# A change to a kernel

A Trainium2 kernel in raw Bass. Each change is traced through the code before it is run; then its result is given, and at the end why.

## The inputs

From the reference program:

~~~python
D_MODEL = 1024
BATCH = 1
SEQ = 128
DEPTH = 2
DEC_BATCH = 1
DEC_SEQ = 1024
PAST_LEN = 128
GRID_W = 64
N_MIXERS = 3
N_SC = len(range(0, DEPTH, N_MIXERS))
N_MLA = len(range(1, DEPTH, N_MIXERS))
N_HY = len(range(2, DEPTH, N_MIXERS))
D_FF = 4 * D_MODEL
MOD_CHUNKS = 6
EPS = 1e-6
N_HEADS = 16
QK_NOPE = 64
ROPE_DIM = 32
AXIS_ROPE = ROPE_DIM // 2
QK_DIM = QK_NOPE + ROPE_DIM
V_DIM = 64
Q_RANK = 384
KV_RANK = 256
ROPE_THETA = 10000.0
Q_BLOCK = 128
HY_EMB = 33
HY_BANDS = (HY_EMB - 1) // 2
HY_ORDER = 64
HY_TARGET = 1e-2
HY_FAST = 0.3
HY_SLOW = 1.5
kernel_name = 'hybrid_conv_mla_hyena_diffusion_step'
F32 = jnp.float32
~~~

The reference program's inputs, by name, type and shape:

~~~text
x_prompt: float32 [1, 128, 1024]
x_sample: float32 [1, 1024, 1024]
cache_ckv: float32 [1, 1, 128, 256]
cache_kpe: float32 [1, 1, 128, 32]
c: float32 [1, 1024]
c_ctx: float32 [1024]
norm1_g: float32 [2, 1024]
norm2_g: float32 [2, 1024]
mod_w: float32 [2, 1024, 6144]
mod_b: float32 [2, 6144]
mlp_w1: float32 [2, 1024, 4096]
mlp_w2: float32 [2, 4096, 1024]
sc_w_in: float32 [1, 1024, 3072]
sc_conv_w: float32 [1, 3, 1024]
sc_conv_b: float32 [1, 1024]
sc_w_out: float32 [1, 1024, 1024]
mla_w_dq: float32 [1, 1024, 384]
mla_q_norm_g: float32 [1, 384]
mla_w_uq: float32 [1, 384, 1536]
mla_w_dkv: float32 [1, 1024, 288]
mla_kv_norm_g: float32 [1, 256]
mla_w_ukv: float32 [1, 256, 2048]
mla_qn_g: float32 [1, 96]
mla_kn_g: float32 [1, 96]
mla_w_o: float32 [1, 1024, 1024]
hy_w_in: float32 [0, 1024, 3072]
hy_conv_w: float32 [0, 3, 3072]
hy_conv_b: float32 [0, 3072]
hy_f_w0: float32 [0, 33, 64]
hy_f_b0: float32 [0, 64]
hy_f_w1: float32 [0, 64, 64]
hy_f_b1: float32 [0, 64]
hy_f_w2: float32 [0, 64, 64]
hy_f_b2: float32 [0, 64]
hy_f_w3: float32 [0, 64, 2048]
hy_sin_freq: float32 [0, 64]
hy_bias: float32 [0, 1024]
hy_w_out: float32 [0, 1024, 1024]
~~~

## The kernel

This version passes the check below. Parts that the changes do not touch are left out, as marked.

~~~python
from contextlib import ExitStack
import concourse.bass as bass
from concourse import mybir
from concourse.alu_op_type import AluOpType as ALU
ACT = mybir.ActivationFunctionType
AX_X = mybir.AxisListType.X
F32 = mybir.dt.float32
F32R = mybir.dt.float32r
ds = bass.ds
P = 128
D = 1024
KT = D // P
NS, NP = 1024, 128
N = NS + NP
NT = N // P
TB = 384
BANK = 512
# ... lines 18 to 24 left out
HEADS, NOPE, ROPE, QK, VD = 16, 64, 32, 96, 64
# ... lines 26 to 28 left out
KTILES = KEYS // P
# ... lines 30 to 36 left out
STEPS = 19
STEP = [(k, q * 512, 512, q) for q in range(2) for k in (0, 1, 2, 3, 4, 5, 6, 7, CACHE_K)] + [(PROMPT_K, NS, NP, 2)]
PR = 3
# ... lines 40 to 79 left out
U_V, U_TURN, U_QK, U_MAX = 3, 6, 8, 1
U_PAIR = U_V + U_TURN + U_QK + U_MAX + U_TURN + U_MAX
# ... lines 82 to 87 left out
class Place:
    def __init__(self, **at):
        self.at, self.step, self.i = dict(at), {}, None
    def enter(self, i, **step):
        self.i, self.step, self.entered = i, step, dict(self.at)
    def leave(self, turns):
        for k, n in self.step.items():
            assert self.at[k] - self.entered[k] == n, (k, self.at[k] - self.entered[k], n)
            self.at[k] = self.entered[k] + n * turns
        for k in self.at:
            assert k in self.step or self.at[k] == self.entered[k], k
        self.i, self.step = None, {}
    def count(self, key, back=0, f=lambda n: n):
        n = self.at[key] - back
        v = f(n)
        if self.i is None or not self.step.get(key):
            return v
        return self.i * (f(n + self.step[key]) - v) + v
def build(nc, T, outs):
    y_prompt, y_sample, new_ckv, new_kpe = outs
    with ExitStack() as ctx:
        def sem(name):
            return ctx.enter_context(nc.semaphore(name))
# ... lines 111 to 113 left out
        def new(name, shape, dt=F32):
            words = 1
            for n in shape[1:]:
                words *= n
            t = at(name, shape, dt, cursor[0])
            cursor[0] += (words * 4 + 31) // 32 * 32
            return t
# ... lines 121 to 123 left out
        eps = new("eps", [P, 1])
# ... lines 125 to 130 left out
        rstd = new("rstd", [P, N])
        rot_cos, rot_sin, rot_a, rot_b = (
            at(f"rot{k}", [P, NT, ROPE], F32, cursor[0] - N * 4 + k * NT * ROPE * 4) for k in range(4))
        kpe = new("kpe", [P, KTILES, ROPE])
        kpe_rot = new("kpe_rot", [P, KTILES, ROPE])
        kpe_sq = new("kpe_sq", [P, KTILES])
        g_q = new("g_q", [P, QK])
        g_k = new("g_k", [P, QK])
# ... lines 139 to 166 left out
        TW = N + 4
        tmp = [new(f"tmp{s}", [P, TW]) for s in range(4)]
# ... lines 169 to 171 left out
        q_tok = new("q_tok", [P, NT, 2, QK])
        k_tok = new("k_tok", [P, KTILES, 2, QK])
        v_hi = new("v_hi", [P, KTILES, 3 * VD], F32R)
        v_lo = new("v_lo", [P, KTILES, 3 * VD], F32R)
# ... lines 176 to 178 left out
        kT_lo = [new(f"kT_lo{s}", [QROWS, KEYS], F32R) for s in range(2)]
        p32, p_lo, p_hi = [], [], []
        for s in range(PR):
# ... lines 182 to 188 stand in the diff
        row_max = new("row_max", [P, NT])
        assert cursor[0] <= TOP, (cursor[0], TOP)
        ps = nc.alloc_psum_tensor("ps", [P, 8 * BANK], F32)
        def bank(k, n=BANK):
            return ps[:, k * BANK:k * BANK + n]
        def stage_ps(s):
            return ps[:, 3 * (s % 2) * BANK:3 * (s % 2 + 1) * BANK].rearrange("p (t n) -> p t n", t=3)[:, :, 0:TB]
        def parts(s, tile):
            v = stage_ps(s)
# ... lines 198 to 200 left out
        def cols3(tile):
            return tile.rearrange("p (t n) -> p t n", t=3)
        def unit_ps(k):
            return (7, 0, 1, 2)[k % 4] * BANK
# ... lines 205 to 214 left out
        stage_free = sem("stage_free")
# ... lines 216 to 219 left out
        turn_out = sem("turn_out")
        cond_act = sem("cond_act")
        cond_ready = sem("cond_ready")
# ... lines 223 to 229 stand in the diff
        h_lo_done = sem("h_lo_done")
        relu_done = sem("relu_done")
        hid_hi_done = sem("hid_hi_done")
# ... lines 233 to 239 left out
        unit_done = sem("unit_done")
        unit_hi = sem("unit_hi")
        unit_free = sem("unit_free")
# ... lines 243 to 257 stand in the diff
        x_dram = nc.dram_tensor("x_spill", [P, KT, N], F32, kind="Internal").ap()
        def rows(ap):
            return ap.rearrange("(k p) n -> p k n", p=P)
# ... lines 261 to 269 left out
        def _(sp):
            L = Place(b=0, m=FIRST_MODS)
            def load(*pieces):
# ... lines 273 to 277 left out
                for off, kt, n, src in pieces:
                    dst = w_raw[s][:, off:off + kt * n].rearrange("p (k n) -> p k n", k=kt)
                    sp.dma_start(dst, src).then_inc(w_loaded[s], 16)
                L.at["b"] += 1
            def load_mod(l, col):
                s = L.at["m"] % 2
                src = mod_v[l][:, :, ds(col, P)]
                sp.lower_ap_dma(src)
                if L.i is not None or L.at["m"] >= FIRST_MODS + 2:
                    sp.wait_ge(mod_mm, L.count("m", 1))
                sp.dma_start(mod_raw[s][:, :].rearrange("p (k n) -> p k n", k=KT), src).then_inc(m_loaded[s], 16)
                L.at["m"] += 1
            sp.dma_start(vec_in[0:2 * MODS, 0, :], T["mod_b"].rearrange("l (m p) -> (l m) p", p=P)).then_inc(vec_loaded, 16)
            for name, src in (("norm1_g", T["norm1_g"].rearrange("l (m p) -> (l m) p", p=P)),
# ... lines 292 to 299 left out
                sp.dma_start(vec_in[a:z, 1, :], src).then_inc(vec_loaded, 16)
# ... lines 301 to 311 left out
            sp.dma_start(kpe[:, CACHE_K, :], T["cache_kpe"][0, 0]).then_inc(gains_in, 16)
            sp.dma_start(g_q[:, :], T["mla_qn_g"].to_broadcast([P, QK])).then_inc(gains_in, 16)
            sp.dma_start(g_k[:, :], T["mla_kn_g"].to_broadcast([P, QK])).then_inc(gains_in, 16)
# ... lines 315 to 343 left out
            if LAYERS > 1:
# ... lines 345 to 360 left out
                sp.wait_ge(o_free, 2 + 3 * HEADS)
# ... lines 362 to 374 left out
        def _(pool):
            L = Place(b=0)
            A = Place(j=0)
            pool.memset(ones[:, :], 1.0).then_inc(stage_free, 1)
            pool.memset(eps[:, :], EPS).then_inc(stage_free, 1)
# ... lines 380 to 385 left out
            def split_pairs(n):
                with pool.Fori(0, n) as i:
                    L.enter(i, b=2)
# ... lines 389 to 391 left out
            def p_low(head, j):
                n = NP if j == STEPS - 1 else BANK
                s = (head * STEPS + j) % PR
# ... lines 395 to 399 left out
            if LAYERS > 1:
                pool.wait_ge(h_lo_done, 4 * KT + QT + CT)
                pool.wait_ge(x_spilled, 16)
                done = {}
                for part, value, signal in ((v_hi[:, :, VD:2 * VD], 1.0, p_free), (v_lo[:, :, VD:2 * VD], 0.0, p_free),
                                            (qT_lo[0][QK:QROWS, :], 0.0, p_free),
                                            (kT_lo[0][QK:QROWS, :], 0.0, o_free), (kT_lo[1][QK:QROWS, :], 0.0, o_free),
                                            (kT_hi[0][QK:QROWS, :], 1.0, arena_ready),
                                            (kT_hi[1][QK:QROWS, :], 1.0, arena_ready),
                                            (qT_lo[1][QK:QROWS, :], 0.0, arena_ready)):
                    pool.memset(part.bitcast(F32), value).then_inc(signal, 1)
                    done[signal.name] = done.get(signal.name, 0) + 1
# ... lines 412 to 415 left out
                with pool.Fori(0, PAIRS - 1) as p:
                    L.enter(p, b=2)
                    A.enter(p, j=2 * STEPS)
                    for head in range(2):
                        for j in range(STEPS):
# ... lines 421 to 425 left out
                for head in range(2):
                    for j in range(STEPS):
                        p_low(head, j)
                split_lo()
                split_pairs((B_END - B_WO - 2) // 2)
        @block.scalar
# ... lines 432 to 438 stand in the diff
                act.wait_ge(w_loaded[s], L.count("b", 0, raw_loaded))
                if B_ATT <= b - 2 < B_WO:
                    act.wait_ge(unit_done, L.count("b", 2, attention_released))
# ... lines 442 to 444 left out
                L.at["b"] += 1
            def rms(src, n, width):
                for j in range(n):
# ... lines 448 to 461 stand in the diff
                shift = layer * MODS + 3 * which * KT
                for j in range(KT):
                    act.wait_ge(t_done, C["t"] + 1)
                    for a, z, c in SEGS:
                        ins = act.activation(h_hi[:, j, a:z], tmp[j % 2][:, a:z], ACT.Identity,
                                             bias=mod[:, shift + j, c:c + 1])
                    ins.then_inc(h_hi_done, 1)
                    C["t"] += 1
            def split_rows(src):
                for j in range(KT):
                    act.activation(h_hi[:, j, :], src[:, j, :], ACT.Copy).then_inc(h_hi_done, 1)
            def out_blocks(apart=False):
# ... lines 474 to 480 left out
                with act.Fori(0, n) as i:
                    L.enter(i, b=2, s=2)
                    two()
                    L.leave(n)
            def chunk(last=False):
                for k in range(2 * HT):
                    if not (last and k == 2 * HT - 1):
                        split_hi()
                    if k < HT:
                        act.wait_ge(stage_done, L.count("s", 1))
                        act.activation(cols3(tmp[0][:, 0:N]), stage_ps(L.at["s"]), ACT.Relu).then_inc(relu_done, 1)
                        L.at["s"] += 1
                        act.wait_ge(stage_free, L.count("s"))
                        act.activation(hid_hi[:, k, :], tmp[1][:, 0:N], ACT.Copy).then_inc(hid_hi_done, 1)
# ... lines 495 to 497 left out
            def mlp(last=False):
                n = CHUNKS - 1 if last else CHUNKS
                with act.Fori(0, n) as c:
                    L.enter(c, b=2 * HT, s=3 * HT, hid=HT)
# ... lines 502 to 506 left out
            for k, name in enumerate(("c", "c_ctx")):
                a, z = VEC[name]
                ins = act.activation(cond_tmp[:, :, k], vec[:, a:z], ACT.Exp, scale=-1.0)
# ... lines 510 to 513 left out
            def in_blocks():
                for k in range(6):
                    split_hi()
                    if k % 3 == 0:
                        act.wait_ge(stage_done, L.count("s", 1))
                        act.wait_ge(stage_free, L.count("s"))
                        act.activation(cols3(tmp[0][:, 0:N]), stage_ps(L.at["s"]), ACT.Copy).then_inc(stage_free, 1)
                    L.at["s"] += 1
            with act.Fori(0, KT // 2) as i:
                L.enter(i, b=6, s=6)
                in_blocks()
                L.leave(KT // 2)
            act.wait_ge(stage_free, L.at["s"])
# ... lines 527 to 530 left out
            if LAYERS > 1:
                norm(1, 0)
                for k in range(QT + CT + 1):
                    split_hi(block_words(L.at["b"]))
                    L.at["s"] += 1
                    if k == 0:
                        act.wait_ge(h_lo_done, 4 * KT)
                        act.dma_start(x_dram, x[:, :, :]).then_inc(x_spilled, 16)
                act.wait_ge(stage_free, L.at["s"])
# ... lines 540 to 551 left out
                act.dma_start(new_kpe[0, 0], kpe[:, PROMPT_K, :]).then_inc(new_stored, 16)
# ... lines 553 to 556 left out
                def v_units(k):
                    for a, z in groups(KTILES, 4):
                        b0 = unit_ps(k)
                        unit_high(v_cols(v_hi, a, z), ps[:, b0:b0 + (z - a) * 2 * VD].rearrange(
                            "p (t h n) -> p t h n", h=2, n=VD))
                        k += 1
                def turn_units(k, s):
                    for dst, tiles in ((qT_hi[s], NT), (kT_hi[s], KTILES)):
                        for a, z in groups(tiles, 4):
                            b0 = unit_ps(k)
                            unit_high(dst[0:QK, a * P:z * P], ps[0:QK, b0:b0 + (z - a) * P])
# ... lines 568 to 576 stand in the diff
                    pos = head * STEPS + j
                    s = pos % PR
                    act.wait_ge(s_mm, A.count("j", -1))
                    act.wait_ge(p_free, A.count("j", -2 if pos < 2 else -1))
                    act.activation(p32[s][:, 0:n], bank(3 + pos % 2, n), ACT.Exp, scale=SCALE).then_inc(p_exp, 1)
# ... lines 582 to 598 stand in the diff
                            step(head, j)
                            if head == 0 and j == 1:
                                v_units(0)
                                turn_units(U_V, 1)
                                if not last:
                                    A.at["u"] += U_QK
                            if head == 0 and j == STEPS - 1:
                                A.at["u"] += U_MAX
                            if head == 1 and j == TURN_AT + 2 and not last:
                                turn_units(U_V + U_TURN + U_QK + U_MAX, 0)
# ... lines 609 to 620 stand in the diff
                turn_units(U_QK, 0)
                split_hi(block_words(B_ATT))
# ... lines 623 to 629 stand in the diff
                pair(True)
                act.wait_ge(o_free, 2 + 3 * HEADS)
                split_rows(o32)
# ... lines 633 to 636 left out
        def _(pe):
            L = Place(b=0, s=2, m=0, hid=0)
            C = dict(turn=0, acc=0, h=0)
# ... lines 640 to 645 left out
            def stage(w0, tiles, src, ready=None):
                s, slot = L.at["s"], L.at["b"] % 2
                pe.wait_ge(stage_free, L.count("s", 1))
                v = stage_ps(s)
                for k in range(tiles):
# ... lines 651 to 653 left out
                    ins = three([(v[:, t, :], t) for t in range(3)], k, k == 0, k == tiles - 1,
                                [w_hi[slot][:, w:w + P], w_lo[slot][:, w:w + P]],
                                [lambda t, r=r: r[:, k, t * TB:(t + 1) * TB] for r in src])
# ... lines 657 to 664 left out
            def h_ready(base):
                return lambda k: pe.wait_ge(h_lo_done, base + k + 1)
# ... lines 667 to 679 left out
            def turn(pieces, out_free):
                b = 6 + C["turn"] % 2
                if out_free > 0:
                    pe.wait_ge(turn_out, out_free)
                for k, (src, rows_) in enumerate(pieces):
                    ins = pe.transpose(ps[:, b * BANK + k * P:b * BANK + k * P + rows_], src, ident[0:rows_, 0:rows_])
                ins.then_inc(turn_mm, 1)
                C["turn"] += 1
            def sum_squares(n):
                s = L.at["s"]
                C["acc"] += n - 1
                pe.wait_ge(acc_done, C["acc"])
                pe.wait_ge(stage_free, s - 1)
# ... lines 693 to 724 left out
            pe.wait_ge(turn_out, C["turn"])
            for m in range(FIRST_MODS):
                mod_tile(mod_first[:, m % MOD_SLOTS, :], mf_loaded[m % MOD_SLOTS], 16 * (m // MOD_SLOTS + 1))
            pe.wait_ge(stage_free, 2)
# ... lines 729 to 749 left out
            if LAYERS > 1:
# ... lines 751 to 757 left out
                pe.wait_ge(stage_free, L.at["s"])
# ... lines 759 to 766 left out
                pe.wait_ge(h_lo_done, C["h"])
                pe.wait_ge(stage_free, L.at["s"])
# ... lines 769 to 842 left out
                def values(head, j):
                    pos = head * STEPS + j
                    kt, q0, n, qb = STEP[j]
                    g = head * 3 + qb
                    first, last = j in (0, 9, 18), j in (8, 17, 18)
                    if first:
                        pe.wait_ge(o_free, A.count("g", -1))
                    pe.wait_ge(p_lo_done, A.count("j", -1))
                    ins = three([(bank(5 + g % 2, n), 0)], 0, first, last,
                                [r[:, kt, head * VD:head * VD + P] for r in (v_hi, v_lo)],
                                [lambda _, r=r: r[pos % PR][:, 0:n] for r in (p_hi, p_lo)])
                    ins.then_inc(p_free, 1)
# ... lines 855 to 857 left out
                def pair(last):
                    for head in range(2):
# ... lines 860 to 862 left out
                        if head == 0:
                            weights()
                            kv_units(0, 1, 0)
                            turn_units(U_V, 1)
                            if not last:
                                qk_units(U_V + U_TURN)
                                A.at["tok"] += 1
                            pe.wait_ge(unit_free, A.count("u", (0 if last else U_QK) + U_TURN))
                        for j in range(STEPS):
                            if j + 2 < STEPS:
                                scores(head, j + 2)
                            values(head, j)
                            if head == 0:
                                if 2 <= j < 2 + NT:
                                    max_tile(1, j - 2)
                                if j == 13:
                                    max_unit(U_V + U_TURN + U_QK)
                            elif not last:
                                k = U_V + U_TURN + U_QK + U_MAX
# ... lines 882 to 885 left out
                                if j == STEPS - 1:
                                    max_unit(k + U_TURN)
# ... lines 888 to 892 left out
                max_unit(U_QK + U_TURN)
                with pe.Fori(0, PAIRS - 1) as p:
                    L.enter(p, b=2)
                    A.enter(p, j=2 * STEPS, u=U_PAIR, g=6, m=2 * NT, tok=1)
# ... lines 897 to 903 left out
            pe.wait_ge(stage_free, L.at["s"])
            for t in range(NT):
                for g in range(2):
                    turn([(x[:, 4 * g + k, t * P:(t + 1) * P], P) for k in range(4)], C["turn"] - 1)
            assert C["turn"] == TURNS, C["turn"]
        @block.vector
# ... lines 910 to 916 stand in the diff
                dve.wait_ge(dve_self, S.count("n"))
            def mod_out(index):
                dve.wait_ge(mod_mm, L.count("m", -1))
                b = 6 + L.at["m"] % 2
                dve.tensor_scalar(mod[:, ds(index, 1), :].rearrange("p a c -> p (a c)"), bank(b, 2),
                                  mod_bias[:, ds(index, 1)], None, ALU.add).then_inc(mod_done, 1)
                L.at["m"] += 1
            def turn_out_(outs):
                b = 6 + C["turn"] % 2
                dve.wait_ge(turn_mm, C["turn"] + 1)
                ins = outs(b * BANK)
                ins.then_inc(turn_out, 1)
                C["turn"] += 1
            def add_squares(n):
                for j in range(1, n):
# ... lines 932 to 940 stand in the diff
                dve.wait_ge(mod_done, scale + KT)
                g0 = VEC["norm1_g" if which == 0 else "norm2_g"][0] + layer * KT
                gv = vec[:, g0:g0 + KT].unsqueeze(2).to_broadcast([P, KT, 2])
# ... lines 944 to 955 stand in the diff
                    ins.then_inc(t_done, 1)
                    C["t"] += 1
                scaled(0)
                for j in range(KT):
# ... lines 960 to 964 left out
                    for a, z, c in SEGS:
                        ins = dve.scalar_tensor_tensor(h_lo[:, j, a:z], tmp[j % 2][:, a:z],
                                                       mod[:, shift + j, c:c + 1], h_hi[:, j, a:z].bitcast(F32),
                                                       ALU.add, ALU.subtract)
                    ins.then_inc(h_lo_done, 1)
            def low_rows(dst, src, hi, n):
                for j in range(n):
                    C["h"] += 1
                    dve.wait_ge(h_hi_done, C["h"])
                    dve.tensor_tensor(dst[:, j, :], src[:, j, :], hi[:, j, :].bitcast(F32),
                                      ALU.subtract).then_inc(h_lo_done, 1)
            def residual(j, gate):
                dve.wait_ge(stage_done, L.count("s", 1))
                dve.wait_ge(stage_free, L.count("s"))
                tile = x[:, ds(j, 1), :].rearrange("p a n -> p (a n)")
                for v, xt, c in parts(L.at["s"], tile):
                    ins = dve.scalar_tensor_tensor(xt, v, mod[:, ds(gate, 1), c:c + 1].rearrange("p a c -> p (a c)"), xt,
                                                   ALU.mult, ALU.add)
                ins.then_inc(stage_free, 1)
                L.at["s"] += 1
            def out_blocks(layer, mods):
                with dve.Fori(0, KT // 2) as i:
                    L.enter(i, s=2, m=2 if mods else 0)
# ... lines 988 to 992 left out
            def mlp(layer, mods):
                gate = layer * MODS + 5 * KT
                with dve.Fori(0, CHUNKS) as c:
                    L.enter(c, s=3 * HT, hid=HT, m=6 if mods else 0)
                    for k in range(2 * HT):
                        if k < HT:
                            dve.wait_ge(stage_done, L.count("s", 1))
                            dve.wait_ge(relu_done, L.count("hid", -1))
                            if k == 0:
                                dve.wait_ge(stage_free, L.count("s"))
                            else:
                                dve.wait_ge(hid_lo_done, L.count("hid"))
                            dve.scalar_tensor_tensor(cols3(tmp[1][:, 0:N]), stage_ps(L.at["s"]), 0.0,
                                                     cols3(tmp[0][:, 0:N]), ALU.max, ALU.mult).then_inc(stage_free, 1)
                            L.at["s"] += 1
                            dve.wait_ge(stage_free, L.count("s"))
                            dve.wait_ge(hid_hi_done, L.count("hid", -1))
                            dve.tensor_tensor(hid_lo[:, k, :], tmp[1][:, 0:N], hid_hi[:, k, :].bitcast(F32),
# ... lines 1011 to 1028 left out
            for t in range(NT):
                for g in range(2):
                    turn_out_(lambda b: dve.tensor_copy(x[:, 4 * g:4 * g + 4, t * P:(t + 1) * P],
                                                        ps[:, b:b + 4 * P].rearrange("p (k n) -> p k n", k=4)))
# ... lines 1033 to 1035 left out
            pad = tmp[1]
            dve.wait_ge(h_lo_done, C["h"])
            for c in (0, NS + 1, NS + 2, N + 3):
                ins = dve.memset(pad[:, c:c + 1], 0.0)
            own(ins)
            taps, bias0 = VEC["conv_w"][0], VEC["conv_b"][0]
            W2 = N + 2
            with dve.Fori(0, KT // 2) as i:
                L.enter(i, s=6, m=6)
                S.enter(i, n=6)
                for f in range(2):
# ... lines 1047 to 1049 left out
                    dve.wait_ge(stage_free, L.count("s"))
                    dst = [pad[:, 1:1 + 2 * TB].rearrange("p (t n) -> p t n", t=2),
                           pad[:, 1 + 2 * TB:1 + NS], pad[:, NS + 3:N + 3]]
                    for o, (v, g, _) in zip(dst, parts(L.at["s"], tmp[0])):
                        ins = dve.tensor_tensor(o, v, g, ALU.mult)
                    ins.then_inc(stage_free, 1)
                    L.at["s"] += 1
                    mod_out(i * 6 + (FIRST_MODS + 3 * f + 1))
                    dve.wait_ge(stage_free, L.count("s"))
                    col = [vec[:, ds(i * 2 + (taps + w * KT + f), 1)] for w in range(3)]
                    own(dve.tensor_scalar(tmp[2][:, 0:W2], pad[:, 0:W2], col[0],
                                          vec[:, ds(i * 2 + (bias0 + f), 1)], ALU.mult, ALU.add))
                    for w in (1, 2):
                        own(dve.scalar_tensor_tensor(tmp[2][:, 0:W2], pad[:, w:w + W2], col[w], tmp[2][:, 0:W2],
                                                     ALU.mult, ALU.add))
                    dve.wait_ge(stage_done, L.count("s", 1))
                    out = v32[:, ds(i * 2 + f, 1), :].rearrange("p a n -> p (a n)")
                    cv = [tmp[2][:, 0:2 * TB].rearrange("p (t n) -> p t n", t=2), tmp[2][:, 2 * TB:NS],
                          tmp[2][:, NS + 2:W2]]
                    for c, (v, o, _) in zip(cv, parts(L.at["s"], out)):
                        ins = dve.tensor_tensor(o, v, c, ALU.mult)
                    ins.then_inc(stage_free, 1)
                    L.at["s"] += 1
                    mod_out(i * 6 + (FIRST_MODS + 3 * f + 2))
                S.leave(KT // 2)
# ... lines 1075 to 1079 left out
            if LAYERS > 1:
                norm(1, 0)
                for dst in [ql[:, j, :] for j in range(QT)] + [ckv[:, j, 0:N] for j in range(CT)] + [kpe_t[:, :]]:
                    dve.wait_ge(stage_done, L.at["s"] - 1)
                    dve.tensor_copy(cols3(dst), stage_ps(L.at["s"])).then_inc(stage_free, 1)
                    L.at["s"] += 1
                turn_out_(lambda b: dve.tensor_copy(ckv[:, :, N:KEYS], ps[:, b:b + CT * P].rearrange(
                    "p (k n) -> p k n", k=CT)))
                for a, z in groups(NT, 4):
                    turn_out_(lambda b: dve.tensor_copy(kpe[:, a:z, :], ps[:, b:b + (z - a) * P].rearrange(
# ... lines 1090 to 1098 stand in the diff
                        C["t"] += 1
                    dve.wait_ge(t_done, C["t"])
                    low_rows(lo, t, hi, n)
                latent_norm(ql, QT, N, VEC["q_norm_g"][0], ql_hi, ql_lo)
                latent_norm(ckv, CT, KEYS, VEC["kv_norm_g"][0], ckv_hi, ckv_lo)
                turn_out_(lambda b: dve.tensor_copy(ckv_out[:, :], ps[:, b:b + KVR]))
                dve.wait_ge(gains_in, 16 * 4)
                dve.wait_ge(turn_out, C["turn"])
                def halves(ap):
                    return ap.rearrange("p t (a s d) -> p t a s d", a=2, s=2)
                def gains(g, tiles):
                    return g[:, NOPE:QK].unsqueeze(1).to_broadcast([P, tiles, ROPE])
                dve.tensor_tensor(rot_cos[:, :, :], trig[:, 0, :, :], gains(g_q, NT), ALU.mult)
                for s in range(2):
                    ins = dve.tensor_tensor(halves(rot_sin[:, :, :])[:, :, :, s, :], halves(trig[:, 1, :, :])[:, :, :, s, :],
                                            halves(gains(g_q, NT))[:, :, :, 1 - s, :], ALU.mult)
                dve.tensor_tensor(g_qk[:, :], g_q[:, 0:NOPE], g_k[:, 0:NOPE], ALU.mult)
                own(dve.tensor_tensor(kpe_rot[:, :, :], kpe[:, :, :], gains(g_k, KTILES), ALU.mult))
                dve.tensor_tensor(rot_a[:, :, :], kpe_rot[:, 0:NT, :], trig[:, 0, :, :], ALU.mult)
                for s in range(2):
                    ins = dve.tensor_tensor(halves(rot_b[:, :, :])[:, :, :, s, :],
                                            halves(kpe_rot[:, 0:NT, :])[:, :, :, 1 - s, :],
                                            halves(trig[:, 1, :, :])[:, :, :, s, :], ALU.mult)
                own(ins)
                own(dve.tensor_tensor(kpe_rot[:, 0:NT, :], rot_a[:, :, :], rot_b[:, :, :], ALU.add))
# ... lines 1124 to 1130 stand in the diff
                A = Place(j=0, u=0, g=0, m=0, r=0)
                def unit_out(ins):
                    ins.then_inc(unit_free, 1)
                    A.at["u"] += 1
                def unit_low(out, in_, hi):
                    A.at["hi"] += 1
                    dve.wait_ge(unit_hi, A.count("hi"))
                    unit_out(dve.tensor_tensor(out, in_, hi.bitcast(F32), ALU.subtract))
                A.at["hi"] = 0
                def v_units(k):
                    for a, z in groups(KTILES, 4):
                        b0 = unit_ps(k)
                        unit_low(v_cols(v_lo, a, z), ps[:, b0:b0 + (z - a) * 2 * VD].rearrange(
                            "p (t h n) -> p t h n", h=2, n=VD), v_cols(v_hi, a, z))
                        k += 1
                def turn_units(k, s):
                    for hi, lo, tiles in ((qT_hi[s], qT_lo[s], NT), (kT_hi[s], kT_lo[s], KTILES)):
                        for a, z in groups(tiles, 4):
                            b0 = unit_ps(k)
                            unit_low(lo[0:QK, a * P:z * P], ps[0:QK, b0:b0 + (z - a) * P], hi[0:QK, a * P:z * P])
                            k += 1
                def qk_units(k):
                    for a, z in groups(NT, 2):
                        dve.wait_ge(unit_done, A.count("u", -1))
                        b0 = unit_ps(k)
                        unit_out(dve.tensor_copy(q_tok[:, a:z, :, :].rearrange("p t h n -> p (t h n)"),
                                                 ps[:, b0:b0 + (z - a) * 2 * QK]))
                        k += 1
                    for a, z in groups(KTILES, 4):
                        dve.wait_ge(unit_done, A.count("u", -1))
                        b0 = unit_ps(k)
                        unit_out(dve.tensor_copy(k_tok[:, a:z, :, 0:NOPE], ps[:, b0:b0 + (z - a) * 2 * NOPE].rearrange(
                            "p (t h n) -> p t h n", h=2, n=NOPE)))
                        k += 1
                def squares(lo, hi):
                    for i in range(lo, min(hi, 2 * NT + 2 * KTILES)):
                        if i < 2 * NT:
                            row = q_tok[:, i // 2, i % 2, :]
# ... lines 1169 to 1175 stand in the diff
                    squares(4 * NT, 2 * NT + 2 * KTILES)
                    k = ssq[:, 2 * NT:].rearrange("p (t h) -> p t h", h=2)
                    dve.tensor_tensor(k, k, kpe_sq[:, :].unsqueeze(2).to_broadcast([P, KTILES, 2]),
                                      ALU.add).then_inc(ssq_done, 1)
                def rotate_and_scale():
                    for h in range(2):
                        qr = q_tok[:, :, h, NOPE:QK]
                        dve.tensor_tensor(rot_a[:, :, :], qr, rot_cos[:, :, :], ALU.mult)
                        for s in range(2):
                            ins = dve.tensor_tensor(halves(rot_b[:, :, :])[:, :, :, s, :], halves(qr)[:, :, :, 1 - s, :],
                                                    halves(rot_sin[:, :, :])[:, :, :, s, :], ALU.mult)
                        own(ins)
                        own(dve.tensor_tensor(qr, rot_a[:, :, :], rot_b[:, :, :], ALU.add))
# ... lines 1189 to 1195 stand in the diff
                    dve.tensor_tensor(kn, kn, rk.unsqueeze(2).to_broadcast([P, 2 * KTILES, NOPE]), ALU.mult)
                    rk2 = rk.rearrange("p (t h) -> p t h", h=2)
                    for h in range(2):
                        ins = dve.tensor_tensor(k_tok[:, :, h, NOPE:QK], kpe_rot[:, :, :],
                                                rk2[:, :, h].unsqueeze(2).to_broadcast([P, KTILES, ROPE]), ALU.mult)
                    ins.then_inc(tok_ready, 1)
                def max_out(t):
                    n = NP if t == NT - 1 else NS + P
                    dve.wait_ge(max_mm, A.count("m", -1))
                    dve.tensor_reduce(row_max[:, t:t + 1], ps[:, 0:n], AX_X, ALU.max).then_inc(max_free, 1)
                    A.at["m"] += 1
                def max_rows(k, s):
                    dve.wait_ge(unit_done, A.count("u", -1))
                    b0 = unit_ps(k)
                    unit_out(dve.scalar_tensor_tensor(
                        qT_hi[s][QK:QROWS, :].rearrange("r (t n) -> r t n", n=P),
                        ps[0:NT, b0:b0 + P].unsqueeze(1).to_broadcast([NT, NT, P]), -1.0,
                        ident[0:NT, 0:NT].unsqueeze(2).to_broadcast([NT, NT, P]), ALU.mult, ALU.mult))
# ... lines 1214 to 1224 stand in the diff
                    turn_units(U_V, 1)
                    if not last:
                        qk_units(U_V + U_TURN)
# ... lines 1228 to 1234 left out
                    max_rows(U_V + U_TURN + U_QK, 1)
# ... lines 1236 to 1240 left out
                    if not last:
                        turn_units(U_V + U_TURN + U_QK + U_MAX, 0)
# ... lines 1243 to 1246 left out
                    else:
                        output(1, 0, p)
                    if not last:
# ... lines 1250 to 1255 stand in the diff
                    squares(4 * t, 4 * t + 4)
                squares_end()
                rotate_and_scale()
                turn_units(U_QK, 0)
                for t in range(NT):
# ... lines 1261 to 1268 stand in the diff
                pair(True, PAIRS - 1)
                dve.wait_ge(o_free, 2 + 3 * HEADS)
                low_rows(h_lo, o32, h_hi, KT)
# ... lines 1272 to 1275 left out
            dve.wait_ge(stage_free, L.at["s"])
            for t in range(NT):
                for g in range(2):
                    turn_out_(lambda b: dve.tensor_copy(y_out[:, t, 4 * g * P:4 * (g + 1) * P], ps[:, b:b + 4 * P]))
# ... lines 1280 to 1283 left out
def constants():
# ... lines 1285 to 1287 left out
    inv = np.power(theta, -np.arange(0, axis, 2, dtype=np.float32) / np.float32(axis)).astype(np.float32)
    trig = np.zeros((P, 2, NT, ROPE), np.float32)
    trig[:, 0] = 1.0
    for a, where in enumerate((pos // grid_w, pos % grid_w)):
        angle = where.astype(np.float32)[:, None] * inv[None]
        for s in range(2):
            cols = slice(a * axis + s * axis // 2, a * axis + (s + 1) * axis // 2)
# ... lines 1295 to 1300 left out
_OUTS = [((1, NP, D), "float32"), ((1, NS, D), "float32"), ((1, 1, NP, KVR), "float32"), ((1, 1, NP, ROPE), "float32")]
# ... lines 1302 to 1318 left out
~~~

## The check

Each version is built for the chip and then run in the instruction-level simulator with its race detector on. The run must end, and the outputs must be finite and agree with the reference within bounds. A version can fail by a data race, a semaphore race, a deadlock, NaN or inf, wrong values, a read of memory that it has not written, or a refusal by the build. The simulator fills memory that was never written with NaN and refuses most reads of bytes that still belong to an earlier tile. The race detector takes semaphore waits and drains, with what follows from them, as order. Queue order serves between TensorE's matmuls and transposes, except in the row-tile case below; on another engine it does not order a compute instruction's write after an earlier compute instruction's read, whatever the distance. It also counts as data races, when nothing orders them, two engines on one PSUM bank and 32-partition quadrant, reads included; two matmuls from different row tiles of one tiling mode into one bank and quadrant; and two Pool instructions in which different Q7 cores both read or both write the same 16 partitions, the cores being counted from each operand's start partition. A wait on an engine's compute instruction covers its earlier compute instructions. Most reads of SBUF or PSUM bytes last written under another tensor's name are refused, padding included.

## Change 1, to the kernel above

~~~diff
--- before.py
+++ after.py
@@ -182,7 +182,7 @@
             p32.append(new(f"p32_{s}", [P, BANK]))
             p_lo.append(at(f"p_lo{s}", [P, BANK], F32R, cursor[0] - BANK * 4))
             p_hi.append(new(f"p_hi{s}", [P, BANK], F32R))
-        inv = [new(f"inv{s}", [P, BANK]) for s in range(2)]
+        inv = new("inv", [P, BANK])
         junk = new("junk", [P, 4, QK])
         ssq = new("ssq", [P, 2 * NT + 2 * KTILES])
         r_tok = new("r_tok", [P, 2 * NT + 2 * KTILES])
@@ -223,7 +223,6 @@
         gain_done = sem("gain_done")
         sq_done = sem("sq_done")
         acc_done = sem("acc_done")
-        rstd_done = sem("rstd_done")
         dve_self = sem("dve_self")
         t_done = sem("t_done")
         h_hi_done = sem("h_hi_done")
@@ -243,15 +242,13 @@
         max_mm = sem("max_mm")
         max_free = sem("max_free")
         ssq_done = sem("ssq_done")
-        r_log = sem("r_log")
-        r_done = sem("r_done")
+        r_root = sem("r_root")
         tok_ready = sem("tok_ready")
         s_mm = sem("s_mm")
         p_exp = sem("p_exp")
         p_hi_done = sem("p_hi_done")
         p_lo_done = sem("p_lo_done")
         p_free = sem("p_free")
-        inv_log = sem("inv_log")
         inv_done = sem("inv_done")
         o_free = sem("o_free")
         pads_ready = sem("pads_ready")
@@ -432,7 +429,7 @@
         def _(act):
             L = Place(b=0, s=2, hid=0)
             C = dict(sq=0, acc=0, t=0, h=0)
-            A = Place(j=0, u=0, g=0, r=0)
+            A = Place(j=0, u=0, r=0)
             def split_hi(words=WSLOT):
                 b = L.at["b"]
                 s = b % 2
@@ -448,14 +445,11 @@
                     before = C["acc"] + (max(j - 2, 1) if j >= 2 else 0)
                     if before:
                         act.wait_ge(acc_done, before)
-                    act.activation(tmp[j % 2][:, 0:N], src(j), ACT.Square).then_inc(sq_done, 1)
+                    act.activation(tmp[j % 2][:, 0:N], src(j), ACT.Square, scale=width ** -0.5).then_inc(sq_done, 1)
                 C["acc"] += n - 1
                 act.wait_ge(stage_done, L.at["s"] - 1)
-                act.activation(cols3(rstd[:, :]), stage_ps(L.at["s"]), ACT.Ln, bias=eps[:, 0:1],
-                               scale=1.0 / width).then_inc(stage_free, 1)
+                act.activation(cols3(rstd[:, :]), stage_ps(L.at["s"]), ACT.Sqrt, bias=eps[:, 0:1]).then_inc(stage_free, 1)
                 L.at["s"] += 1
-                act.wait_ge(stage_free, L.at["s"])
-                act.activation(rstd[:, :], rstd[:, :], ACT.Exp, scale=-0.5).then_inc(rstd_done, 1)
             def norm(layer, which):
                 act.wait_ge(stage_free, L.at["s"])
                 rms(lambda j: x[:, j, :], KT, D)
@@ -568,9 +562,7 @@
                             k += 1
                 def token_rstd():
                     act.wait_ge(ssq_done, A.count("r", -1))
-                    act.activation(r_tok[:, :], ssq[:, :], ACT.Ln, bias=eps[:, 0:1], scale=1.0 / QK).then_inc(r_log, 1)
-                    act.wait_ge(r_log, A.count("r", -1))
-                    act.activation(r_tok[:, :], r_tok[:, :], ACT.Exp, scale=-0.5).then_inc(r_done, 1)
+                    act.activation(r_tok[:, :], ssq[:, :], ACT.Sqrt, bias=eps[:, 0:1]).then_inc(r_root, 1)
                     A.at["r"] += 1
                 def step(head, j):
                     n = NP if j == STEPS - 1 else BANK
@@ -582,17 +574,6 @@
                     act.wait_ge(p_exp, A.count("j", -1))
                     act.activation(p_hi[s][:, 0:n], p32[s][:, 0:n], ACT.Copy).then_inc(p_hi_done, 1)
                     A.at["j"] += 1
-                def inverse(head, qb, behind):
-                    n = NP if qb == 2 else BANK
-                    g = head * 3 + qb
-                    to, of = (slice(0, VD), slice(VD, P)) if head == 0 else (slice(VD, P), slice(0, VD))
-                    act.wait_ge(p_free, A.count("j", behind - PR))
-                    act.wait_ge(o_free, A.count("g", -1))
-                    pv = ps[of, (5 + g % 2) * BANK:(5 + g % 2) * BANK + n]
-                    act.activation(inv[g % 2][to, 0:n], pv, ACT.Ln).then_inc(inv_log, 1)
-                    act.wait_ge(inv_log, A.count("g", -1))
-                    act.activation(inv[g % 2][to, 0:n], inv[g % 2][to, 0:n], ACT.Exp, scale=-1.0).then_inc(inv_done, 1)
-                    A.at["g"] += 1
                 def pair(last):
                     for head in range(2):
                         for j in range(STEPS):
@@ -609,12 +590,8 @@
                                 A.at["u"] += U_MAX
                             if j == SPLIT_AT and not last:
                                 split_hi(block_words(B_ATT + 1) if head == 0 else WSLOT)
-                            if j == 12:
-                                inverse(head, 0, 4)
                             if head == 0 and j == 15 and not last:
                                 token_rstd()
-                        inverse(head, 1, 1)
-                        inverse(head, 2, 0)
                 split_hi(block_words(B_ATT + 1))
                 A.at["u"] += U_QK
                 token_rstd()
@@ -623,7 +600,7 @@
                 A.at["u"] += U_MAX
                 with act.Fori(0, PAIRS - 1) as p:
                     L.enter(p, b=2)
-                    A.enter(p, j=2 * STEPS, u=U_PAIR, g=6, r=1)
+                    A.enter(p, j=2 * STEPS, u=U_PAIR, r=1)
                     pair(False)
                     A.leave(PAIRS - 1)
                     L.leave(PAIRS - 1)
@@ -910,7 +887,7 @@
         def _(dve):
             L = Place(b=0, s=2, m=0, hid=0)
             S = Place(n=0)
-            C = dict(turn=0, sq=0, t=0, h=0, rstd=0)
+            C = dict(turn=0, sq=0, t=0, h=0, acc=0)
             def own(ins):
                 ins.then_inc(dve_self, 1)
                 S.at["n"] += 1
@@ -932,9 +909,13 @@
                     dve.wait_ge(sq_done, C["sq"] + j + 1)
                     a = tmp[0] if j == 1 else tmp[2]
                     dve.tensor_tensor(tmp[2][:, 0:N], a[:, 0:N], tmp[j % 2][:, 0:N], ALU.add).then_inc(acc_done, 1)
-                    C["acc"] = C.get("acc", 0) + 1
+                    C["acc"] += 1
                     dve.wait_ge(acc_done, C["acc"])
                 C["sq"] += n
+            def root():
+                L.at["s"] += 1
+                dve.wait_ge(stage_free, L.at["s"])
+                own(dve.reciprocal(rstd[:, :], rstd[:, :]))
             def norm(layer, which):
                 n = 2 * layer + which
                 scale = layer * MODS + (3 * which + 1) * KT
@@ -944,12 +925,11 @@
                 own(dve.scalar_tensor_tensor(gain[:, n, :, :], mod[:, scale:scale + KT, :], 1.0, gv,
                                              ALU.add, ALU.mult))
                 add_squares(KT)
-                C["rstd"] += 1
-                dve.wait_ge(rstd_done, C["rstd"])
-                L.at["s"] += 1
+                root()
                 shift = layer * MODS + 3 * which * KT
                 def scaled(j):
-                    dve.wait_ge(h_lo_done, C["h"]) if C["h"] else None
+                    if C["h"]:
+                        dve.wait_ge(h_lo_done, C["h"])
                     for a, z, c in SEGS:
                         ins = dve.scalar_tensor_tensor(tmp[j % 2][:, a:z], x[:, j, a:z], gain[:, n, j, c:c + 1],
                                                        rstd[:, a:z], ALU.mult, ALU.mult)
@@ -1090,9 +1070,7 @@
                         "p (k n) -> p k n", k=z - a)[:, :, P - ROPE:P]))
                 def latent_norm(t, n, cols, g0, hi, lo):
                     add_squares(n)
-                    C["rstd"] += 1
-                    dve.wait_ge(rstd_done, C["rstd"])
-                    L.at["s"] += 1
+                    root()
                     for j in range(n):
                         dve.scalar_tensor_tensor(t[:, j, 0:N], t[:, j, 0:N], vec[:, g0 + j:g0 + j + 1], rstd[:, :],
                                                  ALU.mult, ALU.mult).then_inc(t_done, 1)
@@ -1124,7 +1102,7 @@
                 dve.wait_ge(arena_ready, 3)
                 for t in range(KTILES):
                     ins = dve.tensor_tensor_reduce(junk[:, :, :].rearrange("p a n -> p (a n)")[:, t * ROPE:(t + 1) * ROPE],
-                                                   kpe[:, t, :], kpe[:, t, :], 1.0, 0.0, ALU.mult,
+                                                   kpe[:, t, :], kpe[:, t, :], 1.0 / QK, 0.0, ALU.mult,
                                                    ALU.add, kpe_sq[:, t:t + 1])
                 own(ins)
                 dve.wait_ge(new_stored, 32)
@@ -1169,7 +1147,7 @@
                         else:
                             row = k_tok[:, (i - 2 * NT) // 2, i % 2, 0:NOPE]
                         n = QK if i < 2 * NT else NOPE
-                        ins = dve.tensor_tensor_reduce(junk[:, i - lo, 0:n], row, row, 1.0, 0.0, ALU.mult, ALU.add,
+                        ins = dve.tensor_tensor_reduce(junk[:, i - lo, 0:n], row, row, 1.0 / QK, 0.0, ALU.mult, ALU.add,
                                                        ssq[:, i:i + 1])
                     own(ins)
                 def squares_end():
@@ -1189,7 +1167,8 @@
                     kn = k_tok[:, :, :, 0:NOPE].rearrange("p t h n -> p (t h) n")
                     own(dve.tensor_tensor(kn, kn, g_qk[:, :].unsqueeze(1).to_broadcast([P, 2 * KTILES, NOPE]), ALU.mult))
                     A.at["r"] += 1
-                    dve.wait_ge(r_done, A.count("r"))
+                    dve.wait_ge(r_root, A.count("r"))
+                    own(dve.reciprocal(r_tok[:, :], r_tok[:, :]))
                     q = q_tok[:, :, :, :].rearrange("p t h n -> p (t h) n")
                     dve.tensor_tensor(q, q, r_tok[:, 0:2 * NT].unsqueeze(2).to_broadcast([P, 2 * NT, QK]), ALU.mult)
                     rk = r_tok[:, 2 * NT:]
@@ -1214,11 +1193,14 @@
                 def output(head, qb, p):
                     g = head * 3 + qb
                     n = NP if qb == 2 else BANK
-                    r = slice(head * VD, head * VD + VD)
+                    r, sums = (slice(h * VD, h * VD + VD) for h in (head, 1 - head))
+                    dve.wait_ge(p_free, A.count("j", -(PR + head * STEPS + (9, 18, 19)[qb])))
+                    dve.wait_ge(o_free, A.count("g", -2))
+                    dve.reciprocal(inv[r, 0:n], ps[sums, (5 + g % 2) * BANK:(5 + g % 2) * BANK + n]).then_inc(inv_done, 1)
                     A.at["g"] += 1
                     dve.wait_ge(inv_done, A.count("g"))
                     o = o32[r, ds(p, 1), qb * BANK:qb * BANK + n].rearrange("p a n -> p (a n)")
-                    dve.tensor_tensor(o, ps[r, (5 + g % 2) * BANK:(5 + g % 2) * BANK + n], inv[g % 2][r, 0:n],
+                    dve.tensor_tensor(o, ps[r, (5 + g % 2) * BANK:(5 + g % 2) * BANK + n], inv[r, 0:n],
                                       ALU.mult).then_inc(o_free, 1)
                 def pair(last, p):
                     v_units(0)
@@ -1250,6 +1232,7 @@
                         max_rows(U_V + U_TURN + U_QK + U_MAX + U_TURN, 0)
                     output(1, 1, p)
                     output(1, 2, p)
+                    A.at["j"] += 2 * STEPS
                 qk_units(0)
                 dve.wait_ge(unit_free, A.count("u"))
                 for t in range(NT):
@@ -1261,8 +1244,8 @@
                     max_out(t)
                 max_rows(U_QK + U_TURN, 0)
                 with dve.Fori(0, PAIRS - 1) as p:
-                    A.enter(p, u=U_PAIR, g=6, m=2 * NT, r=1, hi=U_V + 2 * U_TURN)
-                    S.enter(p, n=NT + 6)
+                    A.enter(p, u=U_PAIR, g=6, m=2 * NT, r=1, j=2 * STEPS, hi=U_V + 2 * U_TURN)
+                    S.enter(p, n=NT + 7)
                     pair(False, p)
                     S.leave(PAIRS - 1)
                     A.leave(PAIRS - 1)
~~~

### Trace

1. The diff, in order.
- `inv`: two [P, BANK] tiles become one.
- Semaphores: `rstd_done`, `r_log`, `r_done` and `inv_log` go; `r_root` comes.
- ACT `A` loses key `g`, also in `A.enter`.
- ACT `rms`: Square gets `scale=width ** -0.5`; Ln, wait and Exp become one Sqrt into `rstd`, incrementing `stage_free`.
- ACT `token_rstd`: one Sqrt, `ssq` to `r_tok`, incrementing `r_root`.
- ACT `inverse` and its three calls go.
- DVE `C` gets `acc=0`; new `root()` waits on `stage_free` and inverts `rstd` in place; it is used in `norm` and `latent_norm`.
- DVE squares take factor `1.0 / QK`, for `kpe_sq` and `ssq`.
- `rotate_and_scale` inverts `r_tok` in place after `r_root`.
- `output` waits on `p_free` and `o_free`, then reads the PSUM sums with a reciprocal into `inv`.
- `pair` adds `A.at["j"] += 2 * STEPS`; the loop gets `j=2 * STEPS` and `n=NT + 7`.

2. Arithmetic of `rms`. ACTIVATE computes func(scale*in + bias), so Square gives x²/width. The column sum is then the mean, and Sqrt(mean + eps) followed by a reciprocal is what exp(-0.5 ln(mean + eps)) gave. Mean + eps is positive. For tokens, `kpe_sq` and the per-row sums both carry 1/96, and `squares_end` adds them, so `ssq` holds the mean over 96. The passing call had 1.0 and 0.0 in those two places; with op1 add, a first constant of 1.0 used as a seed would have added 1, so it is a multiplier. The Trainium skill does not say how this instruction treats it. Values agree on that reading.

3. Does `root()` wait for the right increment? `stage_free` starts with two Pool memsets, and `s` starts at 2 on ACT and DVE. First norm: `root` raises DVE's `s` to 3 and waits for 3. Two increments are the memsets, the third is the Sqrt. The removed ACT line `act.wait_ge(stage_free, L.at["s"])` used the same number. `L.at["s"] += 1` stood at the same place in both callers, so later stage numbers are unchanged. Could a later stage supply the increment? After a norm, the next stage needs h, which needs `rstd`. After the `ql` norm, the next sum needs `acc_done` from DVE's next `add_squares`, later in DVE's program. Neither can overtake.

4. Hazards on `rstd`. The reciprocal goes through `own`, whose printed last line is `dve.wait_ge(dve_self, S.count("n"))`, so the reads that follow see finished data. That matters, since the Trainium skill warns that a same-engine read after write on VectorE goes stale without a semaphore. Could ACT's Sqrt for `ckv` overwrite `rstd` while DVE scales `ql`? Sqrt waits `stage_done`, the PE sum waits `acc_done`, and DVE issues those adds only after `dve.wait_ge(t_done, C["t"])` for `ql`. Ordered. The `rot` tiles share these bytes and are written after both latent norms; the later norm writes `rstd` afresh before reading it.

5. Waits lost with `rstd_done`. It also told DVE that PE had read `tmp[2]` before the next `add_squares` writes it. `stage_free` now covers that: Sqrt follows `stage_done`, which follows the PE read. On ACT, the work after the Sqrt in `norm` waits for `t_done`, which depends on the reciprocal.

6. `r_tok`. First trip: DVE raises `r` to 1 and waits `r_root` >= 1; the Sqrt made it 1. In the loop trip p the outside call has left r at 1, giving p + 2, matching ACT's count. The reciprocal is under `own`, and the multiplies come after. ACT's next write waits for the next `ssq_done`, issued by DVE after all `r_tok` reads; a wait on an engine's compute instruction covers its earlier compute instructions. Next `ssq` writes follow `r_root`, hence ACT's read. Own count: one extra per non-last pair, and NT + 6 becomes NT + 7, so the assert in `leave` holds.

7. `output` counts. `p_free` starts at three from Pool. DVE's target is j + 3 + head*19 + (9, 18, 19). Trip 0, head 0, qb 0: 12, the three memsets plus values 0 to 8; `last` is at j = 8. qb 1: 21, values to 17. qb 2: 22. Head 1: 31, 40, 41. Trip p adds 38p; the last pair starts at `at["j"]` = 38*(PAIRS-1) after `leave`. The removed ACT waits gave the same targets: after step 12, 13 - (4 - 3) = 12; after step 18, 19 + 2 = 21 and 19 + 3 = 22. Since `A.at["j"]` moves only after `output(1, 2, p)`, the base is steady.

8. One `inv` instead of two: is reuse ordered? `o_free` starts at two, and output g waits for g + 2, so outputs 0 to g - 1 are complete, reads of `inv` included. g = 0 waits for 2, the memsets; trip p adds 6p. `inv_done` is waited at g + 1 before the multiply. Each output writes `inv[r, 0:n]` and reads exactly that, so no unwritten or foreign bytes are touched.

9. Rows and legality. Head 0 uses columns 0 to 127 of `v_hi`: values, then ones, so sums are on rows 64 to 127; r = 0:64, sums = 64:128. Head 1 takes columns 64 to 191, giving the reverse. The slices match. The reciprocal has one PSUM input and an SBUF output at another start quadrant; `max_rows` already moves PSUM rows 0 up to SBUF row QK on DVE. The multiply has one PSUM and one SBUF input with equal starts, so the two-SBUF-input hazard does not arise.

10. PSUM bank 5 + g%2. PE's group g must be complete: step 7. PE's next writer of that bank, group g + 2, waits `o_free` >= g + 3, so output g is done, and its multiply follows the reciprocal through `inv_done`. Group g + 1 uses the other bank, scores use banks 3 and 4, units 7, 0, 1, 2. ACT no longer touches 5 and 6 here.

11. ACT's lost waits in `inverse`. Did something lean on the final `p_free` wait? In the next pair `v_units(0)` overwrites `v_hi` after step pos 1, whose wait is j + 2 with j = 38p + 1, that is 38p + 3: every value matmul of the old pair. Covered. `turn_units(U_V, 1)` overwrites tiles read by old head 1 scores, all covered by `s_mm`. DVE's `v_lo` writes follow its own wait of 41 + 38p. The tail waits for `o_free` 50.

12. Deadlock. DVE's old `inv_done` wait needed the same PE values plus ACT having reached its inverses. The new wait needs only the values and DVE's own earlier output, at the same program places. No edge is added towards ACT. Lines 1228 to 1246 are partly left out, but the calls in them are unchanged.

13. Space falls by 2 KiB per partition. ACT now needs Exp and Sqrt, in different table sets; the Trainium skill says the compiler back end places the loads, so the cost is time only.

14. Weighing: no fault was found. The riskiest new access is the reciprocal of the PSUM sums into the single `inv`; `dve.wait_ge(o_free, A.count("g", -2))` closes its reuse and the `p_free` wait closes its read. What remains is the meaning of the reduce's scale and any leftover name in unprinted lines. The forecast is a pass.

Verdict before the run: it passes the check (chance of passing: 88 in 100).

### Result

The version passed the check.

## Why change 1 passed

A near version failed with a data race:

~~~text
RaceCondition: Single-core race (core 0)
WRITE(inv_123) without proper synchronization with prior op READ(inv_123) which is DVE instruction #899, but this WRITE is only synchronized with DVE instructions through #898.
Prior Instruction I-8186 : DVE TensorTensor out=[dt.float32@o32_85_set:R[DVE_tmp_8191][[9216, 64], [1, 512]]] in=[dt.float32@ps_set+3072:[[4096, 64], [1, 512]], dt.float32@inv_123_set:[[512, 64], [1, 512]]] op=AluOpType.mult  update:S[o_free]++1
Current Instruction I-8196 : DVE Reciprocal wait:S[p_free]>=R[DVE_tmp_8193] out=[dt.float32@inv_123_set:[[512, 64], [1, 128]]] in=[dt.float32@ps_set+264704:[[4096, 64], [1, 128]]]  update:S[inv_done]++1
~~~

From that version to this one:

~~~diff
--- before.py
+++ after.py
@@ -1196,4 +1196,5 @@
                     r, sums = (slice(h * VD, h * VD + VD) for h in (head, 1 - head))
                     dve.wait_ge(p_free, A.count("j", -(PR + head * STEPS + (9, 18, 19)[qb])))
+                    dve.wait_ge(o_free, A.count("g", -2))
                     dve.reciprocal(inv[r, 0:n], ps[sums, (5 + g % 2) * BANK:(5 + g % 2) * BANK + n]).then_inc(inv_done, 1)
                     A.at["g"] += 1
~~~

The riskiest edit is the single `inv`, since every `output` of one head overwrites the rows that the previous one reads. `dve.wait_ge(o_free, A.count("g", -2))` keeps it right. `o_free` starts at 2 from two memsets, so output g waits for g + 2 (plus 6 per trip): all earlier multiplies, and their reads of `inv`, are done.

The near version differs only by that line. Its message pairs a multiply reading `inv` with 512 columns and `ps_set+3072` (bank 6, so g = 1) with a Reciprocal of 128 columns at offset 264704 = 64·4096 + 2560 (bank 5, rows 64 up, so g = 2): head 0, `qb` 1 then 2. The `p_free` wait does not help. Group 2 on PE waits only for `A.count("g", -1)`, which is 3 and covers output 0. "Through #898" is likely the previous reciprocal, known from its `inv_done` wait; #899 is the multiply.

The deciding rule is in the check and the message: on an engine other than TensorE, queue order does not order a compute instruction's write after an earlier compute instruction's read. Before the change, ACT wrote two `inv` tiles after `act.wait_ge(o_free, A.count("g", -1))`, which released the tile used two outputs earlier.

On a chip. No chip run of this version is shown, and a pass in the simulator leaves that open.

The trace in hindsight. The forecast was right. Step 8 decided it, and step 14 named the very access and line that the near run shows. Recounted: `p_free` targets 12, 21, 22, 31, 40, 41; `o_free` g + 2 and 50 at the tail; ACT's 38p + 3; own count NT + 7.



Step 2 guessed that the `1.0 / QK` constant multiplies; the result settles that in the simulator. Step 9 closed the quadrant shift of the reciprocal partly by likeness to `max_rows`; the pass settles that for the build and simulator. Step 12 rested partly on left-out lines around the calls in DVE's `pair`.

To carry over. When a change folds alternating buffers into one, check that each new write on a non-TensorE engine comes behind a wait that covers the last read, even when that read is an earlier instruction on the same engine, where an explicit drain serves too.
